# Opening projection loop of layer 0: reordered activation loads, sum of squares at two tiles per step, and the RMS-norm scale computed inside the loop

A Trainium2 kernel in Tile, reviewed for correctness before it was run.

## The reference

~~~python
import jax, jax.numpy as jnp
from jax import lax
import numpy as np
D_MODEL = 2048
BATCH = 1
SEQ = 512
DEPTH = 2
EXPAND = 2
D_INNER = EXPAND * D_MODEL
CONV_K = 4
EPS = 1e-6
LRU_WIDTH = D_INNER // 2
LRU_BLOCKS = 16
LRU_BLOCK = LRU_WIDTH // LRU_BLOCKS
LRU_C = 8.0
MLSTM_WIDTH = D_INNER - LRU_WIDTH
MLSTM_HEADS = 4
MLSTM_DV = MLSTM_WIDTH // MLSTM_HEADS
MLSTM_DQK = MLSTM_DV // 2
MLSTM_CHUNK = 64
MLSTM_GATE_IN = MLSTM_HEADS * (2 * MLSTM_DQK + MLSTM_DV)
EVEN_IN = LRU_WIDTH + MLSTM_WIDTH + D_INNER
SSD_HEADDIM = 64
SSD_HEADS = D_INNER // SSD_HEADDIM
SSD_GROUPS = 8
SSD_HPG = SSD_HEADS // SSD_GROUPS
SSD_STATE = 128
SSD_CHUNK = 128
SSD_CONV_DIM = D_INNER + 2 * SSD_GROUPS * SSD_STATE
SSD_IN = D_INNER + SSD_CONV_DIM + SSD_HEADS
N_EVEN = (DEPTH + 1) // 2
N_ODD = DEPTH // 2
kernel_name = "hybrid_rglru_mlstm_ssd_trunk"
def rmsnorm(x, w):
    xf = x.astype(jnp.float32)
    y = xf * lax.rsqrt(jnp.mean(xf * xf, axis=-1, keepdims=True) + EPS)
    return (y * w.astype(jnp.float32)).astype(x.dtype)
def causal_conv(x, w, b):
    s = x.shape[1]
    xp = jnp.pad(x, ((0, 0), (CONV_K - 1, 0), (0, 0)))
    y = b + w[0] * xp[:, 0:s]
    for tap in range(1, CONV_K):
        y = y + w[tap] * xp[:, tap:tap + s]
    return y
def rglru(x, w_a, b_a, w_x, b_x, lam):
    bn, s, _ = x.shape
    xb = x.reshape(bn, s, LRU_BLOCKS, LRU_BLOCK)
    r = jax.nn.sigmoid((jnp.einsum('bsni,nij->bsnj', xb, w_a).reshape(bn, s, LRU_WIDTH) + b_a).astype(jnp.float32))
    i = jax.nn.sigmoid((jnp.einsum('bsni,nij->bsnj', xb, w_x).reshape(bn, s, LRU_WIDTH) + b_x).astype(jnp.float32))
    log_a = -LRU_C * r * jax.nn.softplus(-lam.astype(jnp.float32))
    a = jnp.exp(log_a)
    u = jnp.sqrt(-jnp.expm1(2.0 * log_a)) * (i * x.astype(jnp.float32))
    def combine(left, right):
        a1, b1 = left
        a2, b2 = right
        return a1 * a2, a2 * b1 + b2
    _, h = lax.associative_scan(combine, (a, u), axis=1)
    return h
def mlstm_chunkwise(q, k, v, ig, lf):
    bn, nh, s, _ = q.shape
    nc = s // MLSTM_CHUNK
    def chunks(t):
        return jnp.moveaxis(t.reshape(bn, nh, nc, MLSTM_CHUNK, *t.shape[3:]), 2, 0)
    causal = jnp.tril(jnp.ones((MLSTM_CHUNK, MLSTM_CHUNK), dtype=bool))
    def step(carry, inp):
        c_mat, n_vec, m = carry
        qc, kc, vc, ic, fc = inp
        g = jnp.cumsum(fc, axis=-1)
        dmat = jnp.where(causal, g[..., :, None] - g[..., None, :] + ic[..., None, :], -jnp.inf)
        m_inter = g + m[..., None]
        m_j = jnp.maximum(m_inter, jnp.max(dmat, axis=-1))
        sc = jnp.einsum('bhld,bhsd->bhls', qc, kc) * jnp.exp(dmat - m_j[..., None])
        inter = jnp.exp(m_inter - m_j)
        num = jnp.einsum('bhls,bhsv->bhlv', sc, vc) + inter[..., None] * jnp.einsum('bhvd,bhld->bhlv', c_mat, qc)
        den = jnp.sum(sc, axis=-1) + inter * jnp.einsum('bhd,bhld->bhl', n_vec, qc)
        h = num / jnp.maximum(jnp.abs(den), jnp.exp(-m_j))[..., None]
        g_tot = g[..., -1]
        w = g_tot[..., None] - g + ic
        m_new = jnp.maximum(g_tot + m, jnp.max(w, axis=-1))
        decay = jnp.exp(g_tot + m - m_new)
        ws = jnp.exp(w - m_new[..., None])
        c_mat = decay[..., None, None] * c_mat + jnp.einsum('bhs,bhsv,bhsd->bhvd', ws, vc, kc)
        n_vec = decay[..., None] * n_vec + jnp.einsum('bhs,bhsd->bhd', ws, kc)
        return (c_mat, n_vec, m_new), h
    init = (jnp.zeros((bn, nh, MLSTM_DV, MLSTM_DQK), jnp.float32),
            jnp.zeros((bn, nh, MLSTM_DQK), jnp.float32),
            jnp.zeros((bn, nh), jnp.float32))
    _, hs = lax.scan(step, init, (chunks(q), chunks(k), chunks(v), chunks(ig), chunks(lf)))
    return jnp.moveaxis(hs, 0, 2).reshape(bn, nh, s, MLSTM_DV)
def lru_mlstm_layer(x, w_in, conv_l_w, conv_l_b, lru_wa, lru_ba, lru_wx, lru_bx, lru_lam,
                    conv_m_w, conv_m_b, w_q, w_k, w_v, w_o, w_if, b_if, m_norm, w_out):
    bn, s, _ = x.shape
    u = x @ w_in
    x_l, x_m, z = jnp.split(u, [LRU_WIDTH, LRU_WIDTH + MLSTM_WIDTH], axis=-1)
    y_l = rglru(causal_conv(x_l, conv_l_w, conv_l_b), lru_wa, lru_ba, lru_wx, lru_bx, lru_lam)
    x_mc = jax.nn.silu(causal_conv(x_m, conv_m_w, conv_m_b))
    xm_h = x_m.reshape(bn, s, MLSTM_HEADS, MLSTM_DV)
    xmc_h = x_mc.reshape(bn, s, MLSTM_HEADS, MLSTM_DV)
    q = jnp.einsum('bshi,hij->bshj', xmc_h, w_q)
    k = jnp.einsum('bshi,hij->bshj', xmc_h, w_k) * (MLSTM_DQK ** -0.5)
    v = jnp.einsum('bshi,hij->bshj', xm_h, w_v)
    o = jax.nn.sigmoid(jnp.einsum('bshi,hij->bshj', xm_h, w_o).astype(jnp.float32))
    gin = jnp.concatenate([q.reshape(bn, s, -1), k.reshape(bn, s, -1), v.reshape(bn, s, -1)], axis=-1)
    gates = (gin @ w_if + b_if).astype(jnp.float32)
    ig = jnp.transpose(gates[..., :MLSTM_HEADS], (0, 2, 1))
    lf = jnp.transpose(jax.nn.log_sigmoid(gates[..., MLSTM_HEADS:]), (0, 2, 1))
    to_bhs = lambda t: jnp.transpose(t, (0, 2, 1, 3)).astype(jnp.float32)
    h = mlstm_chunkwise(to_bhs(q), to_bhs(k), to_bhs(v), ig, lf)
    h = rmsnorm(jnp.transpose(h, (0, 2, 1, 3)), m_norm)
    y_m = (o * h).reshape(bn, s, MLSTM_WIDTH)
    y = jnp.concatenate([y_l, y_m], axis=-1).astype(x.dtype) * jax.nn.silu(z)
    return y @ w_out
def ssd_scan(xh, dt, a, bm, cm):
    bn, s = xh.shape[:2]
    nc = s // SSD_CHUNK
    ch = lambda t: t.reshape(bn, nc, SSD_CHUNK, *t.shape[2:])
    xdt = ch(xh * dt[..., None])
    da_cs = jnp.cumsum(ch(dt * a), axis=2)
    bm, cm = ch(bm), ch(cm)
    causal = jnp.tril(jnp.ones((SSD_CHUNK, SSD_CHUNK), dtype=bool))
    da_t = jnp.moveaxis(da_cs, 2, -1)
    decay = jnp.exp(jnp.where(causal, da_t[..., :, None] - da_t[..., None, :], -jnp.inf))
    cb = jnp.einsum('bclgn,bcsgn->bcgls', cm, bm)
    y_diag = jnp.einsum('bcgls,bcgels,bcsgep->bclgep', cb, decay, xdt)
    decay_states = jnp.exp(da_cs[:, :, -1:] - da_cs)
    states = jnp.einsum('bclgn,bclge,bclgep->bcgepn', bm, decay_states, xdt)
    chunk_decay = jnp.exp(da_cs[:, :, -1])
    def step(st, inp):
        new_st, dc = inp
        return dc[..., None, None] * st + new_st, st
    init = jnp.zeros((bn, SSD_GROUPS, SSD_HPG, SSD_HEADDIM, SSD_STATE), jnp.float32)
    _, s_in = lax.scan(step, init, (jnp.moveaxis(states, 1, 0), jnp.moveaxis(chunk_decay, 1, 0)))
    s_in = jnp.moveaxis(s_in, 0, 1)
    y_off = jnp.einsum('bclgn,bcgepn,bclge->bclgep', cm, s_in, jnp.exp(da_cs))
    return (y_diag + y_off).reshape(bn, s, SSD_GROUPS, SSD_HPG, SSD_HEADDIM)
def ssd_layer(x, w_in, conv_w, conv_b, dt_bias, a_log, d_skip, gnorm, w_out):
    bn, s, _ = x.shape
    u = x @ w_in
    z, xbc, dt = jnp.split(u, [D_INNER, D_INNER + SSD_CONV_DIM], axis=-1)
    xbc = jax.nn.silu(causal_conv(xbc, conv_w, conv_b))
    xs, bm, cm = jnp.split(xbc, [D_INNER, D_INNER + SSD_GROUPS * SSD_STATE], axis=-1)
    dt = jax.nn.softplus(dt.astype(jnp.float32) + dt_bias.astype(jnp.float32))
    a = -jnp.exp(a_log.astype(jnp.float32)).reshape(SSD_GROUPS, SSD_HPG)
    xh = xs.astype(jnp.float32).reshape(bn, s, SSD_GROUPS, SSD_HPG, SSD_HEADDIM)
    y = ssd_scan(xh, dt.reshape(bn, s, SSD_GROUPS, SSD_HPG), a,
                 bm.astype(jnp.float32).reshape(bn, s, SSD_GROUPS, SSD_STATE),
                 cm.astype(jnp.float32).reshape(bn, s, SSD_GROUPS, SSD_STATE))
    y = y + d_skip.astype(jnp.float32).reshape(SSD_GROUPS, SSD_HPG, 1) * xh
    y = y.reshape(bn, s, D_INNER).astype(x.dtype) * jax.nn.silu(z)
    y = rmsnorm(y.reshape(bn, s, SSD_GROUPS, D_INNER // SSD_GROUPS),
                gnorm.reshape(SSD_GROUPS, D_INNER // SSD_GROUPS)).reshape(bn, s, D_INNER)
    return y @ w_out
def setup_inputs(seed: int = 0) -> dict:
    key = jax.random.key(seed)
    ks = iter(jax.random.split(key, 40))
    nrm = lambda shape, scale: jax.random.normal(next(ks), shape, jnp.float32) * scale
    uni = lambda shape, lo, hi: jax.random.uniform(next(ks), shape, jnp.float32, lo, hi)
    ne, no, h = N_EVEN, N_ODD, MLSTM_HEADS
    x = jax.random.normal(next(ks), (BATCH, SEQ, D_MODEL), jnp.float32)
    a0 = uni((ne, LRU_WIDTH), 0.9, 0.999) ** (1.0 / LRU_C)
    dt0 = jnp.exp(uni((no, SSD_HEADS), float(np.log(1e-3)), float(np.log(1e-1))))
    return {
        "x": x,
        "e_norm": 1.0 + nrm((ne, D_MODEL), 0.05),
        "e_w_in": nrm((ne, D_MODEL, EVEN_IN), D_MODEL ** -0.5),
        "e_conv_l_w": nrm((ne, CONV_K, LRU_WIDTH), 0.5),
        "e_conv_l_b": nrm((ne, LRU_WIDTH), 0.02),
        "e_lru_wa": nrm((ne, LRU_BLOCKS, LRU_BLOCK, LRU_BLOCK), LRU_BLOCK ** -0.5),
        "e_lru_ba": nrm((ne, LRU_WIDTH), 0.02),
        "e_lru_wx": nrm((ne, LRU_BLOCKS, LRU_BLOCK, LRU_BLOCK), LRU_BLOCK ** -0.5),
        "e_lru_bx": nrm((ne, LRU_WIDTH), 0.02),
        "e_lru_lam": jnp.log(a0) - jnp.log1p(-a0),
        "e_conv_m_w": nrm((ne, CONV_K, MLSTM_WIDTH), 0.5),
        "e_conv_m_b": nrm((ne, MLSTM_WIDTH), 0.02),
        "e_w_q": nrm((ne, h, MLSTM_DV, MLSTM_DQK), MLSTM_DV ** -0.5),
        "e_w_k": nrm((ne, h, MLSTM_DV, MLSTM_DQK), MLSTM_DV ** -0.5),
        "e_w_v": nrm((ne, h, MLSTM_DV, MLSTM_DV), MLSTM_DV ** -0.5),
        "e_w_o": nrm((ne, h, MLSTM_DV, MLSTM_DV), MLSTM_DV ** -0.5),
        "e_w_if": nrm((ne, MLSTM_GATE_IN, 2 * h), MLSTM_GATE_IN ** -0.5),
        "e_b_if": jnp.concatenate([nrm((ne, h), 0.1), uni((ne, h), 3.0, 6.0)], axis=-1),
        "e_m_norm": 1.0 + nrm((ne, h, MLSTM_DV), 0.05),
        "e_w_out": nrm((ne, D_INNER, D_MODEL), D_INNER ** -0.5),
        "o_norm": 1.0 + nrm((no, D_MODEL), 0.05),
        "o_w_in": nrm((no, D_MODEL, SSD_IN), D_MODEL ** -0.5),
        "o_conv_w": nrm((no, CONV_K, SSD_CONV_DIM), 0.5),
        "o_conv_b": nrm((no, SSD_CONV_DIM), 0.02),
        "o_dt_bias": dt0 + jnp.log(-jnp.expm1(-dt0)),
        "o_a_log": jnp.log(uni((no, SSD_HEADS), 1.0, 16.0)),
        "o_d_skip": 1.0 + nrm((no, SSD_HEADS), 0.1),
        "o_gnorm": 1.0 + nrm((no, D_INNER), 0.05),
        "o_w_out": nrm((no, D_INNER, D_MODEL), D_INNER ** -0.5),
        "final_norm": 1.0 + nrm((D_MODEL,), 0.05),
    }
def reference(x, e_norm, e_w_in, e_conv_l_w, e_conv_l_b, e_lru_wa, e_lru_ba, e_lru_wx, e_lru_bx,
              e_lru_lam, e_conv_m_w, e_conv_m_b, e_w_q, e_w_k, e_w_v, e_w_o, e_w_if, e_b_if,
              e_m_norm, e_w_out, o_norm, o_w_in, o_conv_w, o_conv_b, o_dt_bias, o_a_log,
              o_d_skip, o_gnorm, o_w_out, final_norm):
    for layer in range(DEPTH):
        j = layer // 2
        if layer % 2 == 0:
            x = x + lru_mlstm_layer(
                rmsnorm(x, e_norm[j]), e_w_in[j], e_conv_l_w[j], e_conv_l_b[j], e_lru_wa[j],
                e_lru_ba[j], e_lru_wx[j], e_lru_bx[j], e_lru_lam[j], e_conv_m_w[j], e_conv_m_b[j],
                e_w_q[j], e_w_k[j], e_w_v[j], e_w_o[j], e_w_if[j], e_b_if[j], e_m_norm[j],
                e_w_out[j]).astype(x.dtype)
        else:
            x = x + ssd_layer(
                rmsnorm(x, o_norm[j]), o_w_in[j], o_conv_w[j], o_conv_b[j], o_dt_bias[j],
                o_a_log[j], o_d_skip[j], o_gnorm[j], o_w_out[j]).astype(x.dtype)
    return rmsnorm(x, final_norm)
_drawn_inputs = setup_inputs
def setup_inputs(seed=0):
    import zlib
    import numpy as np
    out = dict(_drawn_inputs(seed))
    spreads = {}
    factors = {'e_lru_ba': 61.584,
     'e_lru_bx': 35.969,
     'e_conv_m_b': 7.497,
     'e_m_norm': 4.146,
     'o_conv_b': 2.949}
    for name, (base, spread) in spreads.items():
        noise = np.random.default_rng([zlib.crc32(name.encode()), seed]).standard_normal(out[name].shape)
        drawn = base * np.exp(spread * noise) if base else spread * noise
        out[name] = __import__('jax').numpy.asarray(drawn.astype(out[name].dtype))
    for name, factor in factors.items():
        out[name] = (out[name] * factor).astype(out[name].dtype)
    return out
~~~

## The kernel before

This version passed the check below.

~~~python
from contextlib import ExitStack
import numpy as np
import concourse.bass as bass
import concourse.tile as tile
from concourse import mybir
from concourse._compat import with_exitstack
F32 = mybir.dt.float32
F32R = mybir.dt.float32r
AF = mybir.ActivationFunctionType
ALU = mybir.AluOpType
PSUM = bass.MemoryType.PSUM
DRAM = bass.MemoryType.DRAM
P = 128
S = 512
D = 2048
KD = D // P
EPS = 1e-6
NH = 4
NG = 8
_W = [
    ("e_norm", 16),
    ("ident", 128), ("mask", 128), ("o_norm", 16), ("f_norm", 16),
    ("cl_w", 64), ("cl_b", 16), ("ba", 16), ("bx", 16), ("lam", 16),
    ("cm_w", 64), ("cm_b", 16), ("m_norm", 16), ("b_i", 1), ("b_f", 1),
    ("oc_w", 192), ("oc_b", 48), ("dskip", 32), ("gnorm", 32),
    ("dt_b", 1), ("a_log", 1), ("gsel", 36),
]
OFF = {}
_o = 0
for _n, _c in _W:
    OFF[_n] = (_o, _c)
    _o += _c
NPAR = _o
NRES = OFF["gsel"][0]
LAG = dict(P=6, rs=2, late=3, dtr=15, CB=5, xtr=6, st=4, yo=1, att_rs=4, vtr=2, aitr=12, num=7, pr=2)
VB = (2, 2)
WARM = 7
QS = [(6, 10)] * (NG - 1) + [(4, 6)]
@with_exitstack
def trunk(ctx, tc, x_t, par, w_in0, w_qkvo, w_lru, w_if, w_out0, w_in1, w_out1, out):
    nc = tc.nc
    v, sc, gp, pe = nc.vector, nc.scalar, nc.gpsimd, nc.tensor
    MUL, ADD, SUB, MAX, MIN = ALU.mult, ALU.add, ALU.subtract, ALU.max, ALU.min
    cst = ctx.enter_context(tc.tile_pool(name="cst", bufs=1))
    pmm = ctx.enter_context(tc.tile_pool(name="pmm", bufs=3, space=PSUM))
    pax = ctx.enter_context(tc.tile_pool(name="pax", bufs=4, space=PSUM))
    pon = ctx.enter_context(tc.tile_pool(name="pon", bufs=1, space=PSUM))
    dr = ctx.enter_context(tc.tile_pool(name="dr", bufs=1, space=DRAM))
    def dma(o, i):
        return nc.sync.dma_start(o, i)
    prm = cst.tile([P, NRES], F32, name="prm")
    def pc(name, j=0, n=1):
        o = OFF[name][0] + j
        return prm[:, o:o + n]
    ident = pc("ident", 0, 128)
    mask = pc("mask", 0, 128)
    eps = cst.tile([P, 1], F32, name="eps")
    v.memset(eps, EPS)
    nlam = pc("e_norm", 0, 16)
    aiT = cst.tile([P, 16], F32, name="aiT")
    na = pc("a_log")[0:64]
    dc = pc("b_i", 0, 2)[0:64]
    wp = ctx.enter_context(tc.tile_pool(name="wp", bufs=1))
    cst3 = ctx.enter_context(tc.tile_pool(name="cst3", bufs=1))
    r_bc = cst3.tile([P, S], F32, name="r_bc")
    acc_t = cst3.tile([P, KD, S], F32, name="acc")
    acc = [acc_t[:, k] for k in range(KD)]
    xh = [cst3.tile([P, S], F32R, name=f"xh{k}") for k in range(KD)]
    xl = [cst3.tile([P, S], F32R, name=f"xl{k}") for k in range(KD)]
    xpairs = list(zip(xh, xl))
    cst2 = ctx.enter_context(tc.tile_pool(name="cst2", bufs=1))
    ones_r = cst2.tile([P, P], F32R, name="ones_r")
    ones = ones_r.bitcast(F32)
    raws = [cst2.tile([P, S + 32], F32, name=f"raw{i}")[:, :S + 3] for i in range(2)]
    for t in raws:
        v.memset(t[:, 0:3], 0.0)
    raw_i = [0]
    def next_raw():
        raw_i[0] += 1
        return raws[raw_i[0] % len(raws)]
    gens = []
    def spawn(g):
        gens.append([0, g])
        step(gens[-1])
    def step(e):
        try:
            e[0] = next(e[1])
        except StopIteration:
            gens.remove(e)
    def tick():
        for e in list(gens):
            e[0] -= 1
            if e[0] <= 0:
                step(e)
    def drain():
        while gens:
            tick()
    last_hi = []
    def load_w(src, dsts=(None, None), ahead=3000):
        out = []
        with tc.high_priority(offset=ahead):
            n = src.shape[-1]
            raw = wp.tile([P, 1024], F32, tag="wraw", name="wraw", bufs=2)
            dma(raw[:, :n], src)
            for i in range(0, n, 512):
                m = min(512, n - i)
                if dsts[i // 512] is None:
                    hi = wp.tile([P, 512], F32R, tag="whi", name="whi", bufs=4)
                    lo = wp.tile([P, 512], F32R, tag="wlo", name="wlo", bufs=4)
                else:
                    hi, lo = dsts[i // 512]
                split(hi[:, :m], lo[:, :m], raw[:, i:i + m])
                out.append((hi, lo))
        return out
    def mm3(ps, w, mov, first, last):
        (wh, wl), (mh, ml) = w, mov
        pe.matmul(ps, wh, mh, start=first, stop=False)
        pe.matmul(ps, wh, ml, start=False, stop=False)
        pe.matmul(ps, wl, mh, start=False, stop=last)
    def chunk(ps, w, mov, k, n):
        hi, lo = w
        for kk in range(4):
            ks = slice(kk * P, (kk + 1) * P)
            mm3(ps, (hi[:, ks], lo[:, ks]), mov[k + kk], k + kk == 0, k + kk == n - 1)
    def proj(ps, w, mov):
        for c in range(2):
            ws = load_w(w[c])
            for i in range(2):
                chunk(ps, ws[i], mov, 8 * c + 4 * i, KD)
                if (c, i) != (1, 1):
                    tick()
    def split(hi, lo, src):
        last_hi[:] = [sc.copy(hi, src)]
        return v.tensor_tensor(lo, src, hi.bitcast(F32), op=SUB)
    def mmt(name="mm"):
        return pmm.tile([P, S], F32, tag="mm", name=name)
    def axt(name="ax"):
        return pax.tile([P, S], F32, tag="ax", name=name)
    def recip(dst, src, w=S):
        for o in range(0, w, P):
            v.reciprocal(dst[:, o:o + P], src[:, o:o + P])
    def rstd(dst, ssq, n):
        hi, lo = st("rh", F32R), st("rl", F32R)
        split(hi, lo, ssq)
        yield LAG["rs"]
        ps = axt("rs")
        pe.matmul(ps, ones_r, hi, start=True, stop=False)
        pe.matmul(ps, ones_r, lo, start=False, stop=True)
        tmp = st("std")
        sc.activation(tmp, ps, AF.Sqrt, bias=eps, scale=1.0 / n)
        recip(dst, tmp)
    def log1p(dst, e, t1, t2):
        v.tensor_scalar(t1, e, 2.0, None, op0=ADD)
        v.reciprocal(t1, t1)
        v.tensor_tensor(t1, e, t1, op=MUL)
        v.tensor_tensor(t2, t1, t1, op=MUL)
        v.tensor_scalar(dst, t2, 1.0 / 15, 1.0 / 13, op0=MUL, op1=ADD)
        for c in (11, 9, 7, 5, 3, 1):
            v.tensor_tensor(dst, dst, t2, op=MUL)
            v.tensor_scalar(dst, dst, 1.0 / c, None, op0=ADD)
        v.scalar_tensor_tensor(dst, t1, 2.0, dst, op0=MUL, op1=MUL)
    def softplus(dst, x, s, t0, t1, t2):
        v.scalar_tensor_tensor(t0, x, -1.0, x, op0=MUL, op1=MAX)
        sc.activation(t0, t0, AF.Exp, scale=-1.0)
        log1p(dst, t0, t1, t2)
        v.tensor_scalar(t0, x, s, 0.0, op0=MUL, op1=MAX)
        v.tensor_tensor(dst, dst, t0, op=ADD)
    def evac(o, a, b, op):
        with tc.high_priority(offset=1000):
            v.tensor_tensor(o, a, b, op=op)
    def conv(dst, raw, w, b):
        sc.activation(dst, raw[:, 3:3 + S], AF.Identity, bias=b, scale=w[:, 3:4])
        for i in range(3):
            v.scalar_tensor_tensor(dst, raw[:, i:i + S], w[:, i:i + 1], dst, op0=MUL, op1=ADD)
    def prenorm(k, norm):
        last_hi[:] = [sc.mul(xh[k], acc[k], pc(norm, k))]
        v.scalar_tensor_tensor(xl[k], acc[k], pc(norm, k), xh[k].bitcast(F32), op0=MUL, op1=SUB)
    def sumsq(src, first, ssq, sq, eng=gp):
        if first:
            sc.activation(ssq, src, AF.Square)
        else:
            sc.activation(sq, src, AF.Square)
            eng.tensor_tensor(ssq, ssq, sq, op=ADD)
    def outproj(w_out, g, ys, js, done=None):
        for j in js:
            if j % 2 == 0:
                ws = load_w(w_out[j // 2, g])
            ps = mmt("po")
            chunk(ps, ws[j % 2], ys, 0, 4)
            evac(acc[j], acc[j], ps, ADD)
            if done is not None:
                done(j)
            tick()
    qd = [dr.tile([2, P, S], F32, name=f"qd{h}") for h in range(NH)]
    kd = [dr.tile([2, P, S], F32, name=f"kd{h}") for h in range(NH)]
    vd = [dr.tile([P, 4, S], F32, name=f"vd{h}") for h in range(NH)]
    od = [dr.tile([4, P, S], F32, name=f"od{h}") for h in range(NH)]
    md = dr.tile([2 * NH, S], F32, name="md")
    pL0 = tc.tile_pool(name="L0", bufs=1)
    L0 = pL0.__enter__()
    sp = [L0, 6]
    def st(name="s", dt=F32):
        return sp[0].tile([P, S], dt, tag="s", name=name, bufs=sp[1])
    zero = st("zero")[:, :P]
    gp.memset(zero, 0.0)
    warm = axt("warm")
    n0 = OFF["ident"][0]
    sc.dma_start(acc_t[:, 0:1], x_t[:, 0:1])
    dma(prm[:, :n0], par[:, :n0])
    raw0 = [wp.tile([P, 1024], F32, tag="wraw", name="wraw", bufs=2) for _ in range(2)]
    for a, b in ((0, 256), (256, 512)):
        dma(raw0[0][:, a:b], w_in0[16, 0, :, a:b])
    dma(acc_t[:, 1:2], x_t[:, 1:2])
    dma(raw0[0][:, 512:], w_in0[16, 0, :, 512:])
    dma(acc_t[:, 2:3], x_t[:, 2:3])
    dma(raw0[1], w_in0[16, 1])
    dma(acc_t[:, 3:4], x_t[:, 3:4])
    dma(acc_t[:, 4:6], x_t[:, 4:6])
    for _ in range(WARM):
        pe.matmul(warm[:, :P], zero, zero, start=True, stop=True)
    sc.activation(aiT[:, 0:1], eps, AF.Square)
    ssq0 = [st("ssq0"), st("ssq0b")]
    def sq_x(k):
        sumsq(acc[k], k < 2, ssq0[k % 2], None if k < 2 else st("sq"), gp if k % 2 else v)
    ps01 = [mmt("xm"), mmt("xm"), mmt("xm"), axt("xm")]
    queue, la, lv = [], None, None
    for k in range(KD):
        if k % 2 == 0:
            if k >= 4:
                raw = wp.tile([P, 1024], F32, tag="wraw", name="wraw", bufs=2)
                dma(raw, w_in0[16 + k // 4, k // 2 % 2])
                if k + 2 < KD:
                    dma(acc_t[:, k + 2:k + 4], x_t[:, k + 2:k + 4])
                if k == 8:
                    dma(prm[:, n0:], par[:, n0:NRES])
            else:
                raw = raw0[k // 2]
        hi = wp.tile([P, 512], F32R, tag="whi", name="whi", bufs=4)
        lo = wp.tile([P, 512], F32R, tag="wlo", name="wlo", bufs=4)
        o = 512 * (k % 2)
        with ExitStack() as q:
            if k:
                q.enter_context(tc.issue_after(la.ins))
                q.enter_context(tc.issue_after(lv.ins))
            prenorm(k, "e_norm")
            if k == 0:
                for i in (0, 256):
                    lv = split(hi[:, i:i + 256], lo[:, i:i + 256], raw[:, i:i + 256])
            else:
                lv = split(hi, lo, raw[:, o:o + 512])
            la = last_hi[0]
            if k >= 4:
                sq_x(k - 4)
        for w, m in ((hi, xh), (hi, xl), (lo, xh)):
            for t in range(4):
                pe.matmul(ps01[t], w[:, t * P:(t + 1) * P], m[k], start=(k == 0 and w is hi and m is xh),
                          stop=(k == KD - 1 and w is lo))
        if k == KD - 4:
            v.tensor_scalar(ones_r, mask, 0.0, 1.0, op0=MUL, op1=ADD)
    for k in range(KD - 4, KD):
        sq_x(k)
    v.tensor_tensor(ssq0[0], ssq0[0], ssq0[1], op=ADD)
    spawn(rstd(r_bc, ssq0[0], D))
    drain()
    def yslot(name):
        return (PB.tile([P, S], F32R, tag="yh", name=name + "h", bufs=6),
                PB.tile([P, S], F32R, tag="yl", name=name + "l", bufs=6))
    def xslot(name):
        return (PA.tile([P, S], F32R, tag="yh", name=name + "h", bufs=8),
                PA.tile([P, S], F32R, tag="yl", name=name + "l", bufs=8))
    pA = tc.tile_pool(name="A", bufs=1)
    PA = pA.__enter__()
    wif = PA.tile([P, 32, 8], F32, name="wif")
    dma(wif, w_if)
    ps_g = pon.tile([P, S], F32, tag="on", name="ps_g")
    v.memset(ps_g, 0.0)
    gcount = [0]
    def gate_mm(kt, rhs):
        for i in range(4):
            pe.matmul(ps_g[32 * i:32 * i + 8, :], wif[:, kt[i]], rhs[i],
                      start=(gcount[0] == 0), stop=(gcount[0] == 7), tile_position=(0, 32 * i))
        gcount[0] += 1
    for h in range(NH):
        xm, xc = [], []
        for t in range(4):
            j = 4 * h + t
            if j > 3:
                ps = axt("xm") if j == 4 else mmt("xm")
                proj(ps, w_in0[16 + j], xpairs)
            else:
                ps = ps01[j]
            raw = next_raw()
            evac(raw[:, 3:], ps, r_bc, MUL)
            m = xslot("xm")
            split(m[0], m[1], raw[:, 3:])
            xm.append(m)
            a = st("ca")
            conv(a, raw, pc("cm_w", 4 * j, 4), pc("cm_b", j))
            s = st("cs")
            sc.activation(s, a, AF.Sigmoid)
            v.tensor_tensor(a, a, s, op=MUL)
            c = xslot("xc")
            split(c[0], c[1], a)
            xc.append(c)
            tick()
            if j == 0:
                softplus(nlam, pc("lam", 0, 16), -1.0, *[st("ln")[:, :16] for _ in range(3)])
                v.tensor_scalar(nlam, nlam, -8.0, None, op0=MUL)
        zm = []
        for t in range(4):
            j = 4 * h + t
            ps = mmt("zm")
            proj(ps, w_in0[48 + j], xpairs)
            z = PA.tile([P, S], F32, tag="zm", name="zm", bufs=4)
            evac(z, ps, r_bc, MUL)
            s = st("zs")
            sc.activation(s, z, AF.Sigmoid)
            v.scalar_tensor_tensor(z, z, pc("m_norm", j), s, op0=MUL, op1=MUL)
            zm.append(z)
            tick()
        def vgen(vt, h, t):
            yield LAG["vtr"]
            pt = axt("vtr")
            for s in range(4):
                pe.transpose(pt[:, s * P:(s + 1) * P], vt[:, s * P:(s + 1) * P], ident)
            vn = PA.tile([P, 4, P], F32, tag="vn", name="vn", bufs=2)
            sc.copy(vn.rearrange("p a b -> p (a b)"), pt)
            dma(vd[h][:, :, t * P:(t + 1) * P], vn)
        def ggen(kt, rhs):
            yield 2
            gate_mm(kt, rhs)
        vts = []
        for t in range(4):
            if t % 2 == 0:
                ws = load_w(w_qkvo[h, 2 + t // 2])
            ps = mmt("v")
            chunk(ps, ws[t % 2], xm, 0, 4)
            vt = PA.tile([P, S], F32, tag="vt", name="vt", bufs=5)
            sc.copy(vt, ps)
            vts.append(vt)
            spawn(vgen(vt, h, t))
            tick()
        spawn(ggen([16 + 4 * h + t for t in range(4)], vts))
        for t in range(4):
            if t % 2 == 0:
                ws = load_w(w_qkvo[h, 4 + t // 2])
            ps = mmt("o")
            chunk(ps, ws[t % 2], xm, 0, 4)
            s = st("os")
            sc.activation(s, ps, AF.Sigmoid)
            v.tensor_tensor(zm[t], zm[t], s, op=MUL)
            dma(od[h][t], zm[t])
            tick()
        qk = []
        for t in range(4):
            if t % 2 == 0:
                ws = load_w(w_qkvo[h, 0 + t // 2])
            ps = mmt("qk")
            chunk(ps, ws[t % 2], xc, 0, 4)
            q = PA.tile([P, S], F32, tag="qk", name="qk", bufs=4)
            if t < 2:
                sc.copy(q, ps)
                dma(qd[h][t], q)
            else:
                sc.activation(q, ps, AF.Copy, scale=1.0 / 16)
                dma(kd[h][t - 2], q)
            qk.append(q)
            tick()
        spawn(ggen([2 * h, 2 * h + 1, 8 + 2 * h, 9 + 2 * h], qk))
    ready = []
    def gates():
        gsel = st("gsel")[:, :NPAR - NRES]
        dma(gsel, par[:, NRES:])
        g_s = st("gs")
        sc.copy(g_s, ps_g)
        yield 1
        pg = axt("pg")
        pe.matmul(pg[0:36], gsel, g_s, start=True, stop=True)
        g_i, g_f, g_t0, g_t1, g_t2 = [st(f"g{i}")[0:4] for i in range(5)]
        g_G = st("gG")[0:4]
        v.tensor_scalar(g_i, pg[0:4], pc("b_i")[0:4], None, op0=ADD)
        sc.copy(g_f, pg[32:36])
        v.tensor_scalar(g_f, g_f, pc("b_f")[0:4], None, op0=ADD)
        softplus(g_G, g_f, -1.0, g_t0, g_t1, g_t2)
        for c in range(4):
            cs = slice(c * P, (c + 1) * P)
            v.tensor_tensor_scan(g_t0[:, cs], ones[0:4], g_G[:, cs],
                                 0.0 if c == 0 else g_t0[:, c * P - 1:c * P], op0=MUL, op1=ADD)
        v.tensor_tensor(g_i, g_i, g_t0, op=ADD)
        v.tensor_tensor_scan(g_t1, g_i, g_i, 0.0, op0=MAX, op1=MAX)
        v.tensor_tensor(g_t2, g_t0, g_t1, op=SUB)
        sc.activation(g_t2, g_t2, AF.Exp)
        dma(md[0:NH], g_t1)
        dma(md[NH:2 * NH], g_t2)
        ready.append(True)
        yield LAG["aitr"]
        pt = axt("aitr")
        for s in range(4):
            pe.transpose(pt[:, 4 * s:4 * s + 4], g_i[:, s * P:(s + 1) * P], ident[0:4, 0:4])
        sc.copy(aiT, pt[:, 0:16])
        ready.append(True)
    def lru_tile(j, out_y):
        ps = mmt("xl")
        proj(ps, w_in0[j], xpairs)
        raw = next_raw()
        evac(raw[:, 3:], ps, r_bc, MUL)
        xc = PB.tile([P, S], F32, tag="xc", name="xc", bufs=1)
        conv(xc, raw, pc("cl_w", 4 * j, 4), pc("cl_b", j))
        ch = PB.tile([P, S], F32R, tag="ch", name="ch", bufs=1)
        cl = PB.tile([P, S], F32R, tag="cl", name="cl", bufs=1)
        split(ch, cl, xc)
        tick()
        psz = mmt("zl")
        proj(psz, w_in0[32 + j], xpairs)
        z = PB.tile([P, S], F32, tag="z", name="z", bufs=1)
        evac(z, psz, r_bc, MUL)
        spawn(lru_gates(j, xc, ch, cl, z, out_y))
        tick()
    def lru_gates(j, xc, ch, cl, z, out_y):
        yield LAG["pr"]
        (wh, wl), = load_w(w_lru[j])
        pr, pi = axt("pr"), axt("pi")
        for b, pg in ((0, pr), (1, pi)):
            ws = slice(b * P, (b + 1) * P)
            mm3(pg, (wh[:, ws], wl[:, ws]), (ch, cl), True, True)
        r = st("r")
        i = st("i")
        s = st("zs")
        sc.activation(r, pr, AF.Sigmoid, bias=pc("ba", j))
        sc.activation(i, pi, AF.Sigmoid, bias=pc("bx", j))
        sc.activation(s, z, AF.Sigmoid)
        v.tensor_tensor(z, z, s, op=MUL)
        v.tensor_tensor(i, i, xc, op=MUL)
        v.tensor_scalar(r, r, nlam[:, j:j + 1], None, op0=MUL)
        a = st("a")
        sc.activation(a, r, AF.Exp)
        sc.activation(r, r, AF.Tanh, scale=-1.0)
        a2 = st("a2")
        sc.activation(a2, a, AF.Square)
        v.scalar_tensor_tensor(r, a2, 1.0, r, op0=ADD, op1=MUL)
        sc.activation(r, r, AF.Sqrt)
        v.tensor_tensor(i, i, r, op=MUL)
        v.tensor_tensor_scan(r, a, i, 0.0, op0=MUL, op1=ADD)
        v.tensor_tensor(r, r, z, op=MUL)
        y = yslot("yl")
        split(y[0], y[1], r)
        out_y.append(y)
    def attention(h, yl, out_y):
        def at(name):
            return PB.tile([P, S], F32, tag="at", name=name, bufs=6)
        q = [at("q") for _ in range(2)]
        k = [at("k") for _ in range(2)]
        for t in range(2):
            dma(q[t], qd[h][t])
            dma(k[t], kd[h][t])
        while not ready:
            yield 1
        M, em = at("M"), at("em")
        dma(M, md[h].partition_broadcast(P))
        dma(em, md[NH + h].partition_broadcast(P))
        yield LAG["P"]
        while len(ready) < 2:
            yield 1
        pt = []
        for j in range(4):
            n = S - j * P
            if j < 3:
                p = st("Pt")[:, :n]
            else:
                p = PB.tile([P, n], F32, tag="P3", name="Pt", bufs=1)
            v.tensor_scalar(p, M[:, j * P:], aiT[:, 4 * j + h:4 * j + h + 1], 0.0, op0=SUB, op1=MAX)
            sc.activation(p, p, AF.Exp, scale=-1.0)
            gp.tensor_tensor(p[:, :P], p[:, :P], mask, op=MUL)
            ps = axt("S")
            for t in range(2):
                pe.matmul(ps[:, :n], k[t][:, j * P:(j + 1) * P], q[t][:, j * P:],
                          start=(t == 0), stop=(t == 1))
            v.tensor_tensor(p, p, ps[:, :n], op=MUL)
            if j < 3:
                ph = PB.tile([P, n], F32R, tag=f"Ph{j}", name="Ph", bufs=1)
                pl = PB.tile([P, n], F32R, tag=f"Pl{j}", name="Pl", bufs=1)
                split(ph, pl, p)
                p = (ph, pl)
            pt.append(p)
            if j == 1:
                yield 1
        hs = []
        def load_v(t):
            V = PB.tile([P, 4, P], F32, tag="V", name="V", bufs=VB[0])
            dma(V, vd[h][:, :, t * P:(t + 1) * P])
            vh = PB.tile([P, 3 * P], F32R, tag="vh", name="vh", bufs=VB[1])
            vl = PB.tile([P, 3 * P], F32R, tag="vl", name="vl", bufs=VB[1])
            split(vh, vl, V[:, 0:3].rearrange("p a b -> p (a b)"))
            return V, vh, vl
        vt = load_v(0)
        yield LAG["num"]
        for t in range(4):
            V, vh, vl = vt
            pn = axt("num")
            for j in range(3):
                js = slice(j * P, (j + 1) * P)
                mm3(pn[:, j * P:], (vh[:, js], vl[:, js]), pt[j], j == 0, False)
            pe.matmul(pn[:, 3 * P:], V[:, 3], pt[3], start=False, stop=True)
            if t == 0:
                pd = axt("den")
                for j in range(3):
                    pe.matmul(pd[:, j * P:], ones_r, pt[j][0], start=(j == 0), stop=False)
                    pe.matmul(pd[:, j * P:], ones_r, pt[j][1], start=False, stop=False)
                pe.matmul(pd[:, 3 * P:], ones, pt[3], start=False, stop=True)
                ad = st("ad")
                sc.activation(ad, pd, AF.Abs)
                v.tensor_tensor(em, em, ad, op=MAX)
                recip(em, em)
                ssq = st("ssq")
            if t < 3:
                vt = load_v(t + 1)
            hh = at("h")
            v.tensor_tensor(hh, pn, em, op=MUL)
            hs.append(hh)
            sumsq(hh, t == 0, ssq, None if t == 0 else st("sq"))
            yield 2
        yield LAG["att_rs"]
        yield from rstd(ssq, ssq, S)
        while len(yl) < 4:
            yield 1
        for t in range(4):
            og = PB.tile([P, S], F32, tag="og", name="og", bufs=1)
            dma(og, od[h][t])
            v.tensor_tensor(og, og, ssq, op=MUL)
            v.tensor_tensor(hs[t], hs[t], og, op=MUL)
            y = yslot("ym") if h < NH - 1 else xpairs[t]
            split(y[0], y[1], hs[t])
            out_y.append(y)
    drain()
    pA.__exit__(None, None, None)
    pB = tc.tile_pool(name="B", bufs=1)
    PB = pB.__enter__()
    spawn(gates())
    pend = None
    for g in range(4):
        yl, ym = [], []
        spawn(attention(g, yl, ym))
        for t in range(4):
            lru_tile(4 * g + t, yl)
            if t < 2 and pend is not None:
                assert len(pend[t]) == 4
                outproj(w_out0, 4 * t + g - 1, pend[t], range(KD if t == 0 or g < 3 else 8))
        pend = (yl, ym)
        if g == 2:
            ym2 = ym
    outproj(w_out0, 6, ym2, range(8, KD))
    while len(ym) < 4:
        tick()
    outproj(w_out0, 7, ym, range(KD))
    assert len(yl) == 4
    ssq1 = st("ssq1")
    def last(j):
        prenorm(j, "o_norm")
        sumsq(acc[j], j == 0, ssq1, None if j == 0 else st("sq"))
    outproj(w_out0, 3, yl, range(KD), done=last)
    dad = dr.tile([64, S], F32, name="dad")
    ed = dr.tile([64, S], F32, name="ed")
    dcd = dr.tile([64, 2], F32, name="dcd")
    ps = mmt("dt")
    proj(ps, w_in1[80], xpairs)
    spawn(rstd(r_bc, ssq1, D))
    drain()
    pB.__exit__(None, None, None)
    pL0.__exit__(None, None, None)
    L1 = ctx.enter_context(tc.tile_pool(name="L1", bufs=1))
    sp[0], sp[1] = L1, 5
    def lt(tag, bufs=1, shape=(P, S), dt=F32):
        return L1.tile(list(shape), dt, tag=tag, name=tag, bufs=bufs)
    dasT, dtT, dwT = [lt(n, shape=(P, 4, 64)) for n in ("dasT", "dtT", "dwT")]
    dcb = lt("dcb", shape=(P, 64, 2))
    def dtgen():
        d0, dt, t0, t1, t2 = [lt("xs", 5)[0:64] for _ in range(5)]
        v.tensor_tensor(d0, ps[0:64], r_bc[0:64], op=MUL)
        v.tensor_scalar(d0, d0, pc("dt_b")[0:64], None, op0=ADD)
        softplus(dt, d0, 1.0, t0, t1, t2)
        sc.activation(na, pc("a_log")[0:64], AF.Exp)
        v.tensor_scalar(na, na, -1.0, None, op0=MUL)
        v.tensor_scalar(t0, dt, na, None, op0=MUL)
        for c in range(4):
            cs = slice(c * P, (c + 1) * P)
            v.tensor_tensor_scan(d0[:, cs], ones[0:64], t0[:, cs], 0.0, op0=MUL, op1=ADD)
            sc.activation(t1[:, cs], d0[:, cs], AF.Exp, scale=-1.0, bias=d0[:, (c + 1) * P - 1:(c + 1) * P])
        dma(dad, d0)
        sc.activation(t2, d0, AF.Exp)
        dma(ed, t2)
        v.tensor_copy(dc, t2.rearrange("p (c l) -> p c l", l=P)[:, 1:3, P - 1])
        dma(dcd, dc)
        dma(dcb.rearrange("p a b -> p (a b)"), dcd.rearrange("a b -> (a b)").partition_broadcast(P))
        v.tensor_tensor(t1, t1, dt, op=MUL)
        yield LAG["dtr"]
        for src, dst in ((d0, dasT), (dt, dtT), (t1, dwT)):
            pt = axt("dtr")
            for c in range(4):
                pe.transpose(pt[:, c * 64:(c + 1) * 64], src[:, c * P:(c + 1) * P], ident[0:64, 0:64])
            sc.copy(dst.rearrange("p a b -> p (a b)"), pt[:, 0:256])
        ready.append(True)
    def yslot1(name):
        return lt("yh", 6, dt=F32R), lt("yl", 6, dt=F32R)
    def xbc(j, dst):
        ps = mmt("xbc")
        proj(ps, w_in1[32 + j], xpairs)
        raw = next_raw()
        evac(raw[:, 3:], ps, r_bc, MUL)
        conv(dst, raw, pc("oc_w", 4 * j, 4), pc("oc_b", j))
        s = st("xs")
        sc.activation(s, dst, AF.Sigmoid)
        v.tensor_tensor(dst, dst, s, op=MUL)
    def bcgen(G):
        Bt, Ct = G["Bt"], G["Ct"]
        CB, Bn = lt("CB", shape=(P, 4, P)), lt("Bn", shape=(P, 3 * P))
        G["CB"], G["Bn"] = CB, Bn
        yield LAG["CB"]
        ps = axt("CB")
        for c in range(4):
            cs = slice(c * P, (c + 1) * P)
            pe.matmul(ps[:, cs], Bt[:, cs], Ct[:, cs], start=True, stop=True)
        v.tensor_tensor(CB, ps.rearrange("p (c l) -> p c l", l=P),
                        mask.unsqueeze(1).to_broadcast([P, 4, P]), op=MUL)
        ps = axt("Btr")
        for c in range(3):
            cs = slice(c * P, (c + 1) * P)
            pe.transpose(ps[:, cs], Bt[:, cs], ident)
        sc.copy(Bn, ps[:, :3 * P])
        G["bc"] = True
    def pair(G, t, xs):
        Ct, CB, Bn = G["Ct"], G["CB"], G["Bn"]
        j = 4 * G["g"] + t
        h0 = 2 * j
        pts = []
        dabs = []
        for e in range(2):
            dab = lt("dab", 2)
            dma(dab, dad[h0 + e].partition_broadcast(P))
            dabs.append(dab)
        E = lt("E", 1)
        dma(E[0:64], ed[h0].partition_broadcast(64))
        dma(E[64:128], ed[h0 + 1].partition_broadcast(64))
        yield LAG["xtr"]
        assert G["bc"] and len(ready) == 3
        ps = axt("xtr")
        for c in range(4):
            cs = slice(c * P, (c + 1) * P)
            pe.transpose(ps[:, cs], xs[:, cs], ident)
        p4 = ps.rearrange("p (c h d) -> p c h d", h=2, d=64)
        xdt = lt("xdt", 2, (P, 4, P))
        xw = lt("xw", 2, (P, 3, P))
        v.tensor_tensor(xw.rearrange("p c (h d) -> p c h d", d=64), p4[:, 0:3],
                        dwT[:, 0:3, h0:h0 + 2].unsqueeze(3).to_broadcast([P, 3, 2, 64]), op=MUL)
        v.tensor_tensor(xdt.rearrange("p c (h d) -> p c h d", d=64), p4,
                        dtT[:, :, h0:h0 + 2].unsqueeze(3).to_broadcast([P, 4, 2, 64]), op=MUL)
        for e in range(2):
            pt = lt("Pt", 2, (P, 4, P))
            for c in range(4):
                v.tensor_scalar(pt[:, c], dabs[e][:, c * P:(c + 1) * P], dasT[:, c, h0 + e:h0 + e + 1], 0.0,
                                op0=SUB, op1=MIN)
            sc.activation(pt, pt, AF.Exp)
            v.tensor_tensor(pt, pt, CB, op=MUL)
            pts.append(pt)
        yield LAG["st"]
        pst = axt("st")
        for c in range(3):
            cs = slice(c * P, (c + 1) * P)
            pe.matmul(pst[:, cs], Bn[:, cs], xw[:, c], start=True, stop=True)
        Sx = lt("Sx", 1, (P, 3, P))
        sc.copy(Sx[:, 0], pst[:, 0:P])
        for c in (1, 2):
            v.tensor_tensor(Sx[:, c].rearrange("p (h d) -> p h d", d=64),
                            Sx[:, c - 1].rearrange("p (h d) -> p h d", d=64),
                            dcb[:, h0:h0 + 2, c - 1].unsqueeze(2).to_broadcast([P, 2, 64]), op=MUL)
            v.tensor_tensor(Sx[:, c], Sx[:, c], pst[:, c * P:(c + 1) * P], op=ADD)
        pd = axt("yd")
        for c in range(4):
            for e in range(2):
                pe.matmul(pd[e * 64:(e + 1) * 64, c * P:(c + 1) * P], xdt[:, c, e * 64:(e + 1) * 64],
                          pts[e][:, c], start=True, stop=True)
        v.scalar_tensor_tensor(xs, xs, pc("dskip", j), pd, op0=MUL, op1=ADD)
        yield LAG["yo"]
        po = axt("yo")
        for c in range(1, 4):
            cs = slice(c * P, (c + 1) * P)
            pe.matmul(po[:, cs], Sx[:, c - 1], Ct[:, cs], start=True, stop=True)
        v.tensor_tensor(E[:, P:], E[:, P:], po[:, P:], op=MUL)
        v.tensor_tensor(xs[:, P:], xs[:, P:], E[:, P:], op=ADD)
        G["y"][t] = xs
    def ztile(G, t):
        j = 4 * G["g"] + t
        ps = mmt("z")
        proj(ps, w_in1[j], xpairs)
        z = lt("z", 1)
        evac(z, ps, r_bc, MUL)
        s = st("zs")
        sc.activation(s, z, AF.Sigmoid)
        v.tensor_tensor(z, z, s, op=MUL)
        def fin():
            while G["y"][t] is None:
                yield 1
            y = G["y"][t]
            v.tensor_tensor(y, y, z, op=MUL)
            if t == 0:
                G["ssq"] = lt("ssq")
            sumsq(y, t == 0, G["ssq"], None if t == 0 else st("sq"))
            G["n"] += 1
        spawn(fin())
    def late(G):
        while G["n"] < 4:
            yield 1
        yield LAG["late"] if G["g"] < NG - 1 else 1
        ssq = G["ssq"]
        yield from rstd(ssq, ssq, S)
        for t in range(4):
            y = G["y"][t]
            v.scalar_tensor_tensor(y, y, pc("gnorm", 4 * G["g"] + t), ssq, op0=MUL, op1=MUL)
            if G["g"] == NG - 1 and t >= 2:
                p = xpairs[KD - 4 + t]
            else:
                p = yslot1("y")
            split(p[0], p[1], y)
            G["out"].append(p)
    spawn(dtgen())
    prev = None
    for g in range(NG):
        G = dict(g=g, bc=False, y=[None] * 4, n=0, out=[])
        G["Bt"], G["Ct"] = lt("Bt"), lt("Ct")
        xbc(32 + g, G["Bt"])
        tick()
        xbc(40 + g, G["Ct"])
        spawn(bcgen(G))
        tick()
        def q(lo, hi):
            if prev is not None and hi > lo:
                assert len(prev["out"]) == 4
                outproj(w_out1, prev["g"], prev["out"], range(lo, hi))
        for t in range(4):
            xs = lt("xs", 5)
            xbc(4 * g + t, xs)
            spawn(pair(G, t, xs))
            tick()
            if t == 1:
                q(0, QS[g][0])
        for t in range(4):
            ztile(G, t)
            tick()
            if t == 1:
                q(*QS[g])
        spawn(late(G))
        q(QS[g][1], KD)
        prev = G
    drain()
    wl = []
    for j in range(0, KD, 2):
        wl += load_w(w_out1[j // 2, NG - 1], (xpairs[j], xpairs[j + 1]) if j < KD - 2 else (None, None))
    H = S // 2
    for hf in range(2):
        hs = slice(hf * H, (hf + 1) * H)
        ssq = st("ssq2")[:, :H]
        for j in range(KD):
            pst = mmt("po")
            for kk in range(4):
                ks = slice(kk * P, (kk + 1) * P)
                y = prev["out"][kk]
                mm3(pst[:, :H], (wl[j][0][:, ks], wl[j][1][:, ks]), (y[0][:, hs], y[1][:, hs]), kk == 0, kk == 3)
            a = acc[j][:, hs]
            evac(a, a, pst[:, :H], ADD)
            if j < KD - 1:
                sumsq(a, j == 0, ssq, None if j == 0 else st("sq")[:, :H])
            else:
                sq = st("sq")[:, :H]
                sc.activation(sq, a, AF.Square)
            sc.mul(a, a, pc("f_norm", j))
        r = r_bc[:, hs]
        ps = axt("rs")
        pe.matmul(ps[:, :H], ones, ssq, start=True, stop=False)
        pe.matmul(ps[:, :H], ones, sq, start=False, stop=True)
        std = st("std")[:, :H]
        sc.activation(std, ps[:, :H], AF.Sqrt, bias=eps, scale=1.0 / D)
        recip(r, std, H)
        done = 0
        for j in range(KD):
            a = acc[j][:, hs]
            (gp if j in (1, 4, 7, 10, 13) else v).tensor_tensor(a, a, r, op=MUL)
            if j in (3, 7, 11, 13, 15):
                dma(out[hf, :, done:j + 1], acc_t[:, done:j + 1, hs])
                done = j + 1
def _cm(vec):
    return np.ascontiguousarray(vec.reshape(-1, P).T)
def _wpack(w):
    k, n = w.shape
    return np.ascontiguousarray(
        w.reshape(k // 1024, 8, P, n // P, P).transpose(3, 0, 2, 1, 4)).reshape(n // P, k // 1024, P, 1024)
def _wpair(w):
    k, n = w.shape
    return np.ascontiguousarray(
        w.reshape(k // 512, 4, P, n // 256, 2, P).transpose(3, 0, 2, 4, 1, 5)).reshape(n // 256, k // 512, P, 1024)
def _kfirst(w):
    q = w[16:20].reshape(4, 2, P, 4, 2, P).transpose(1, 3, 2, 4, 0, 5)
    w[16:20] = q.reshape(4, 2, P, 1024)
    return w
def _taps(w):
    t, c = w.shape
    return np.ascontiguousarray(w.reshape(t, c // P, P).transpose(2, 1, 0)).reshape(P, -1)
def _col(vec, at=0):
    o = np.zeros((P, 1), np.float32)
    o[at:at + vec.shape[0], 0] = vec
    return o
def _pack(i):
    i = {k: np.asarray(a) for k, a in i.items()}
    gsel = np.zeros((P, 36), np.float32)
    for b in range(4):
        for c in range(2 * NH):
            gsel[32 * b + c, c if c < NH else 32 + c - NH] = 1.0
    par = {
        "ident": np.eye(P, dtype=np.float32),
        "mask": np.triu(np.ones((P, P), np.float32)),
        "gsel": gsel,
        "e_norm": _cm(i["e_norm"][0]), "o_norm": _cm(i["o_norm"][0]), "f_norm": _cm(i["final_norm"]),
        "cl_w": _taps(i["e_conv_l_w"][0]), "cl_b": _cm(i["e_conv_l_b"][0]),
        "ba": _cm(i["e_lru_ba"][0]), "bx": _cm(i["e_lru_bx"][0]), "lam": _cm(i["e_lru_lam"][0]),
        "cm_w": _taps(i["e_conv_m_w"][0]), "cm_b": _cm(i["e_conv_m_b"][0]),
        "m_norm": _cm(i["e_m_norm"][0].reshape(-1)),
        "b_i": _col(i["e_b_if"][0, :NH]), "b_f": _col(i["e_b_if"][0, NH:]),
        "oc_w": _taps(i["o_conv_w"][0]), "oc_b": _cm(i["o_conv_b"][0]),
        "dskip": _cm(np.repeat(i["o_d_skip"][0], 64)), "gnorm": _cm(i["o_gnorm"][0]),
        "dt_b": _col(i["o_dt_bias"][0]), "a_log": _col(i["o_a_log"][0]),
    }
    par = np.concatenate([par[n] for n, _ in _W], axis=1)
    w_if = i["e_w_if"][0].reshape(32, P, 2 * NH).transpose(1, 0, 2)
    qkvo = np.stack([
        np.concatenate([_wpair(i[n][0, h])[:, 0] for n in ("e_w_q", "e_w_k", "e_w_v", "e_w_o")])
        for h in range(NH)])
    w1 = i["o_w_in"][0]
    w1 = np.concatenate([w1, np.zeros((D, 64), np.float32)], axis=1)
    return {
        "x_t": np.ascontiguousarray(i["x"][0].T.reshape(KD, P, S).transpose(1, 0, 2)),
        "par": np.ascontiguousarray(par),
        "w_in0": _kfirst(_wpack(i["e_w_in"][0])),
        "w_qkvo": np.ascontiguousarray(qkvo),
        "w_lru": np.concatenate([i["e_lru_wa"][0], i["e_lru_wx"][0]], axis=2),
        "w_if": np.ascontiguousarray(w_if),
        "w_out0": _wpair(i["e_w_out"][0]),
        "w_in1": _wpack(w1),
        "w_out1": _wpair(i["o_w_out"][0]),
    }
def kernel(**inputs):
    import concourse.bacc as bacc
    from concourse.bass_utils import run_bass_kernel_spmd
    packed = _pack(inputs)
    nc = bacc.Bacc("TRN2", target_bir_lowering=False, num_devices=1)
    arrays, args = {}, []
    for name, a in packed.items():
        arrays[f"in_{name}_dram"] = a
        args.append(nc.dram_tensor(f"in_{name}_dram", a.shape, F32, kind="ExternalInput").ap())
    args.append(nc.dram_tensor("out_0_dram", (2, P, KD, S // 2), F32, kind="ExternalOutput").ap())
    with tile.TileContext(nc) as tc:
        trunk(tc, *args)
    r = run_bass_kernel_spmd(nc, [arrays], core_ids=[0])
    o = r.results[0]["out_0_dram"]
    return np.ascontiguousarray(o.transpose(0, 3, 2, 1)).reshape(1, S, D)
~~~

## The change

The first loop streams the 16 activation tiles and the first weights, normalises and splits them, and accumulates four output tiles in PSUM while also building the sum of squares for the RMS norm. The change brings the later activation tiles in sooner and squares two tiles per step from step 4 to step 11. The sum is therefore complete by step 12, where the reciprocal standard deviation `r_bc` is computed. The aim is to hide that chain behind the last three steps of matmuls instead of exposing it after the loop.

~~~diff
--- before.py
+++ after.py
@@ -222,16 +222,16 @@
     ssq0 = [st("ssq0"), st("ssq0b")]
     def sq_x(k):
         sumsq(acc[k], k < 2, ssq0[k % 2], None if k < 2 else st("sq"), gp if k % 2 else v)
     ps01 = [mmt("xm"), mmt("xm"), mmt("xm"), axt("xm")]
-    queue, la, lv = [], None, None
+    la = lv = None
     for k in range(KD):
         if k % 2 == 0:
             if k >= 4:
                 raw = wp.tile([P, 1024], F32, tag="wraw", name="wraw", bufs=2)
                 dma(raw, w_in0[16 + k // 4, k // 2 % 2])
-                if k + 2 < KD:
-                    dma(acc_t[:, k + 2:k + 4], x_t[:, k + 2:k + 4])
+                for i in {4: (6,), 6: (8, 10), 8: (12,), 10: (14,)}.get(k, ()):
+                    dma(acc_t[:, i:i + 2], x_t[:, i:i + 2])
                 if k == 8:
                     dma(prm[:, n0:], par[:, n0:NRES])
             else:
                 raw = raw0[k // 2]
@@ -248,21 +248,20 @@
                     lv = split(hi[:, i:i + 256], lo[:, i:i + 256], raw[:, i:i + 256])
             else:
                 lv = split(hi, lo, raw[:, o:o + 512])
             la = last_hi[0]
-            if k >= 4:
-                sq_x(k - 4)
+            if 4 <= k < 12:
+                sq_x(2 * k - 8)
+                sq_x(2 * k - 7)
         for w, m in ((hi, xh), (hi, xl), (lo, xh)):
             for t in range(4):
                 pe.matmul(ps01[t], w[:, t * P:(t + 1) * P], m[k], start=(k == 0 and w is hi and m is xh),
                           stop=(k == KD - 1 and w is lo))
-        if k == KD - 4:
+        if k == 12:
             v.tensor_scalar(ones_r, mask, 0.0, 1.0, op0=MUL, op1=ADD)
-    for k in range(KD - 4, KD):
-        sq_x(k)
-    v.tensor_tensor(ssq0[0], ssq0[0], ssq0[1], op=ADD)
-    spawn(rstd(r_bc, ssq0[0], D))
-    drain()
+            v.tensor_tensor(ssq0[0], ssq0[0], ssq0[1], op=ADD)
+            spawn(rstd(r_bc, ssq0[0], D))
+            drain()
     def yslot(name):
         return (PB.tile([P, S], F32R, tag="yh", name=name + "h", bufs=6),
                 PB.tile([P, S], F32R, tag="yl", name=name + "l", bufs=6))
     def xslot(name):
~~~

## The check

The check is the build for the chip, then a run in the instruction-level simulator with its race detector on. The run must end, and the outputs must be finite and agree with the reference within bounds. The ways it can end:

A. it passes
B. a data race: two accesses to the same memory (SBUF, PSUM or DRAM) that nothing orders, a PSUM bank conflict among them
C. a semaphore race: a wait that different increments can meet, or an increment or clear that is not ordered with a wait and can change what the wait sees
D. deadlock or hang: instructions wait on each other for ever, whether the build finds the cycle, the simulator stops, or the run times out
E. NaN or inf turns up in an output or on the way
F. wrong values: finite, but they differ from the reference by more than the check allows
G. a read of memory that was never written or still holds another tile's data, or an access out of bounds
H. the build refuses the kernel: no space, an operand or instruction that the hardware rules do not allow, or a check of the builder such as low-precision accumulation
I. the chip stops the program with an error

## The review, before the run

**Coverage of the loads.** Before the loop, tiles 0, 1, 2, 3 and `acc_t[:, 4:6]` are loaded. The table `{4: (6,), 6: (8, 10), 8: (12,), 10: (14,)}` adds 6:8, then 8:10 and 10:12, then 12:14, then 14:16. Every tile is loaded once, in five DMAs as before. All keys are even and at least 4, so each is reached inside its branch.

**Coverage of the squares.** `if 4 <= k < 12` with `sq_x(2 * k - 8)` and `sq_x(2 * k - 7)` gives 0,1 at k=4 and so on up to 14,15 at k=11. That is 16 tiles, each once.

Each square comes after its load in the code:
- Tiles 6,7 are squared at k=7 and loaded at k=4.
- Tiles 8,9 are squared at k=8 and loaded at k=6.
- Tiles 10,11 are squared at k=9 and loaded at k=6.
- Tiles 12,13 are squared at k=10 and loaded at k=8.
- Tiles 14,15 are squared at k=11 and loaded at k=10.

Tile therefore sees a read after a write in every case. `acc` is not modified until `outproj`, so squaring early or late gives the same value. Tiles 0 and 1 still initialise `ssq0[0]` and `ssq0[1]`, and the parity still picks the vector engine or GpSimd. The order of additions is unchanged.

**Combine and rstd at k == 12.** Both accumulators are complete after k=11. `ones_r` is written just before the combine from `mask`, whose DMA is issued at k=8. `rstd` needs `eps`, `ones_r` and the combined sum, and all are written by then. `drain()` finds only this generator in `gens`, so it ends after `LAG["rs"]` ticks and starts no other work. `r_bc` is first read by `evac` after the loop.

**Shared Python state.** `split` inside `rstd` overwrites `last_hi`. However, `la = last_hi[0]` is taken before that at k=12 and again after k=13's own split, so no `issue_after` edge points at the wrong copy. `lv` is not touched by `rstd`. The removed name `queue` has no other use.

**PSUM.** `rs` is the third `ax` tile, after `warm` and `ps01[3]`, out of 4 slots. The `mm` tag holds exactly three. The groups in `ps01` are open while `rs` runs with `start=True`. The Trainium skill's PSUM page says such a start clears written-bits only within the bank it writes. `rs` has its own bank, so the partial sums for k=13..15 still add. The flags on `ps01` are unchanged, with start at k=0 and stop at k=15. The scalar engine reads `rs` after its matmuls, in a bank separate from the running accumulation.

**Slots.** Tag `s` has 6 slots. `zero` leaves early and two slots hold the accumulators, so four remain for `sq`, then `rh`, `rl` and `std`. Each `sq` is freed by its add, which waits only on the square and the running sum. `std` precedes `ca` in code order, and `ca` depends on `r_bc`, so slot order and data order agree. `wraw`, `whi` and `wlo` keep their order.

**Deadlock.** This deserves the least trust, because PE now meets `rs` matmuls before k=13 in the code. They need `rh`, hence the combine, hence the GpSimd add of tile 15, hence the DMA of 14:16. In code order that DMA comes behind `wraw` of k=10, which needs only the splits of k=6 and k=7. Their `whi`/`wlo` slots need matmuls of k=3 at the latest. Nothing in the chain needs k=13 or later. The `issue_after` edges all point to k−1, so they close no cycle.

**Numerics, shapes and space.** The same operations run on the same shapes and dtypes with the same tags and pools. Only their time of issue moves.

A 94%, B 1%, C 0.5%, D 2%, E 0.5%, F 1%, G 0.5%, H 0.5%, I 0%.

Forecast: A

## The result

The version passed the check.

## An earlier try

An earlier version of this change read memory that it had not written, or went out of bounds:

~~~text
RuntimeError: Attempt to read data for sbuf tensor acc_80 (id: 10) accessed memory that's uninitialized
~~~

From that version to this one:

~~~diff
--- before.py
+++ after.py
@@ -229,8 +229,8 @@
             if k >= 4:
                 raw = wp.tile([P, 1024], F32, tag="wraw", name="wraw", bufs=2)
                 dma(raw, w_in0[16 + k // 4, k // 2 % 2])
-                if k + 2 < KD:
-                    dma(acc_t[:, k + 2:k + 4], x_t[:, k + 2:k + 4])
+                for i in {4: (6,), 6: (8, 10), 8: (12,), 10: (14,)}.get(k, ()):
+                    dma(acc_t[:, i:i + 2], x_t[:, i:i + 2])
                 if k == 8:
                     dma(prm[:, n0:], par[:, n0:NRES])
             else:
~~~

## Which parts matter

Each of these was run through the same check:

- the change without its part at lines 226 to 226 (from `queue, la, lv = [], None, None`) of the kernel before: passed the check
- the change without its part at lines 232 to 233 (from `if k + 2 < KD:`) of the kernel before: read memory that it had not written, or went out of bounds ("RuntimeError: Attempt to read data for sbuf tensor acc_80 (id: 10) accessed memory that's uninitialized")
- the change without its part at lines 258 to 264 (from `if k == KD - 4:`) of the kernel before: gave wrong values ("output 0 (1, 512, 2048): relative error 1.235e-01 (under 2e-2 is asked for); farthest at (0, 6, 1304): 0.1333831548690796 for -0.7928956151008606")

## Why

The change is only safe if each activation tile has been loaded, in code order, before it is squared. The squares now run at two tiles per step: `sq_x(2 * k - 8)` and `sq_x(2 * k - 7)` under `if 4 <= k < 12`. Tiles 14 and 15 are therefore squared at k=11.

The old load line, `dma(acc_t[:, k + 2:k + 4], x_t[:, k + 2:k + 4])`, ran at even k from 4. It brought tiles 14 and 15 only at k=12, one step after that square. By the same count every other pair was still in time. Tiles 12 and 13 were loaded and squared in the same step k=10, with the load earlier in the body.

The earlier try kept the old loads and stopped on a read of uninitialised memory in `acc_80`. Leaving out only the load part stopped in the same way. The table `{4: (6,), 6: (8, 10), 8: (12,), 10: (14,)}` moves the last pair to k=10. Once the write precedes the read in code, Tile supplies the wait. When the read comes first, there is no earlier write for it to wait on.

The second place is the tail. The squares in the loop already cover tiles 0 to 15 once. The old `for k in range(KD - 4, KD): sq_x(k)` would add tiles 12 to 15 again. The run that kept this old tail gave finite but wrong values, with relative error 1.235e-01. If all tiles have similar energy, counting 20 tiles for 16 scales the sum by 1.25 and `r_bc` by about 0.89. That size fits the reported error, but the error passes through both layers and was not derived exactly.

In the passing version the combine and `spawn(rstd(r_bc, ssq0[0], D))` sit under `if k == 12`, after the last square at k=11. `ones_r` is written just above them. The following `drain()` exhausts the generator, so the whole chain is emitted before step 13. `evac(raw[:, 3:], ps, r_bc, MUL)` reads `r_bc` after the loop.

The third place is PSUM. The `rs` matmuls now stand, in code order, in the middle of four open accumulation groups. The `mm` tag has three slots for three of the groups. The `ax` tag has four, and `warm`, `ps01[3]` and `rs` are its first three tiles. `rs` thus has its own bank, and its `start=True` cannot clear the written-bits of the groups. In a shared bank `rs`, which fills a whole bank, would have overwritten that group's partial sums, and the matmuls of the remaining steps would have added to the wrong data (not run).

The fourth place is the order of engines. In code, PE meets the `rs` matmuls after step 12 and before step 13. They need the sum, whose last load stands in code at k=10 behind that step's `wraw`. That `wraw` reuses the slot of k=6, which waits for the splits of k=6 and k=7. Nothing in the chain needs step 13, so there is no cycle.

`split` inside `rstd` overwrites `last_hi`, but `la` was taken earlier in the step and is taken again after step 13's own split.

Removing `queue` has no effect. The run without that part passed. The evidence does not show whether the chain is really hidden behind the matmuls, since no timing is printed. No run left out the two-per-step squares alone.

## On a chip

The pass leaves open whether the earlier chain saves time on a chip. By the SBUF page of the Trainium skill, a vector instruction with two SBUF inputs contends with a GpSimd instruction that reads SBUF, and the paired squares split their additions over just these two engines. No chip run is shown.

## The review in hindsight

The forecast was right. The step that decided it was the table of loads against squares, ending in "Tiles 14,15 are squared at k=11 and loaded at k=10." The earlier try and the run without the load part both fail on a read of unwritten `acc`, and by the same count the old schedule misses exactly this pair.

The line "That is 16 tiles, each once" was the other decisive count, because the run that kept the old tail gave wrong values. The deadlock section was called the least trusted place, although both shown failures came from coverage and order of `acc`. The review had nonetheless checked both with numbers, and no run printed here contradicts a step of it.

## What to carry to other kernels

When a consumer in a software-pipelined loop is sped up or moved earlier, write the load step and the use step of every index side by side, and check the last indices first, where a faster consumer overtakes its loads. When work moves into a loop, count that each index is handled exactly once and that the old tail is gone, since double counting can give finite, plausible values. When a new matmul group starts with `start=True` among open accumulation groups, confirm that it has its own bank or writes other quadrants of the bank than they do, and count PSUM slots so that its tile can get one.
